# Bringing the kept residual x2 back from DRAM in four spaced quarters during the w_o stream, with the Vector engine's waits for each quarter

A Trainium2 kernel in raw Bass, reviewed for correctness before it was run.

## The reference

~~~python
import jax, jax.numpy as jnp
from jax import lax
import numpy as np
import math
D_MODEL = 2048
BATCH = 1
SEQ = 256
DEPTH = 1
GRID_W = 64
WIN_R = 8
WIN_C = 16
ATTN_HEADS = 8
HEAD_DIM = 128
D_ATTN = ATTN_HEADS * HEAD_DIM
D_CONV = D_MODEL // 2
CONV_WIDTH = 31
CONV_PAD = CONV_WIDTH // 2
D_FF = -(-8 * D_MODEL // (3 * 256)) * 256
EPS = 1e-6
IN_SPLITS = [D_ATTN, D_ATTN, D_ATTN, D_CONV, D_CONV, D_MODEL, D_MODEL]
N_IN = sum(IN_SPLITS)
def rms_norm(x, g):
    xf = x.astype(jnp.float32)
    y = xf * lax.rsqrt(jnp.mean(xf * xf, axis=-1, keepdims=True) + EPS) * g.astype(jnp.float32)
    return y.astype(x.dtype)
def layer_norm(x, g, b):
    xf = x.astype(jnp.float32)
    mu = jnp.mean(xf, axis=-1, keepdims=True)
    xc = xf - mu
    var = jnp.mean(xc * xc, axis=-1, keepdims=True)
    y = xc * lax.rsqrt(var + EPS) * g.astype(jnp.float32) + b.astype(jnp.float32)
    return y.astype(x.dtype)
def neighbourhood_attention(q, k, v, rpb):
    B, S, H, Dh = q.shape
    rows = S // GRID_W
    kr = min(WIN_R, rows)
    kc = min(WIN_C, GRID_W)
    qg = q.reshape(B, rows, GRID_W, H, Dh)
    kg = k.reshape(B, rows, GRID_W, H, Dh)
    vg = v.reshape(B, rows, GRID_W, H, Dh)
    col = jnp.arange(GRID_W)
    col_start = jnp.clip(col - kc // 2, 0, GRID_W - kc)
    col_idx = col_start[:, None] + jnp.arange(kc)[None, :]
    dc = col_idx - col[:, None]
    rpb_cols = rpb[:, :, dc + WIN_C - 1]
    scale = HEAD_DIM ** -0.5
    def one_row(r):
        r_start = jnp.clip(r - kr // 2, 0, rows - kr)
        kb = lax.dynamic_slice_in_dim(kg, r_start, kr, axis=1)
        vb = lax.dynamic_slice_in_dim(vg, r_start, kr, axis=1)
        kw = kb[:, :, col_idx]
        vw = vb[:, :, col_idx]
        qr = lax.dynamic_index_in_dim(qg, r, axis=1, keepdims=False)
        s = jnp.einsum('bwhd,biwjhd->bhwij', qr, kw).astype(jnp.float32) * scale
        dr = r_start + jnp.arange(kr) - r
        bias = jnp.transpose(rpb_cols[:, dr + WIN_R - 1], (0, 2, 1, 3))
        s = s + bias[None].astype(jnp.float32)
        p = jax.nn.softmax(s.reshape(B, H, GRID_W, kr * kc), axis=-1)
        p = p.reshape(B, H, GRID_W, kr, kc).astype(vw.dtype)
        return jnp.einsum('bhwij,biwjhd->bwhd', p, vw)
    out = lax.map(one_row, jnp.arange(rows))
    return jnp.transpose(out, (1, 0, 2, 3, 4)).reshape(B, S, H * Dh)
def conformer_conv(a, b, w_dw, b_dw, ln_g, ln_b, w_pw):
    z = a * jax.nn.sigmoid(b)
    z = lax.conv_general_dilated(
        z, w_dw[:, None, :].astype(z.dtype), window_strides=(1,),
        padding=[(CONV_PAD, CONV_PAD)],
        dimension_numbers=('NWC', 'WIO', 'NWC'),
        feature_group_count=z.shape[-1]) + b_dw
    z = layer_norm(z, ln_g, ln_b)
    z = jax.nn.silu(z)
    return z @ w_pw
def first_inputs(seed: int = 0) -> dict:
    key = jax.random.key(seed)
    ks = jax.random.split(key, 20)
    f32 = jnp.float32
    nrm = lambda k, shape, s: jax.random.normal(k, shape, f32) * s
    gain = lambda k, n: 1.0 + 0.05 * jax.random.normal(k, (DEPTH, n), f32)
    return {
        'x': jax.random.normal(ks[0], (BATCH, SEQ, D_MODEL), f32),
        'mix_pre_g': gain(ks[1], D_MODEL),
        'mix_post_g': gain(ks[2], D_MODEL),
        'w_in': nrm(ks[3], (DEPTH, D_MODEL, N_IN), D_MODEL ** -0.5),
        'rpb': nrm(ks[4], (DEPTH, ATTN_HEADS, 2 * WIN_R - 1, 2 * WIN_C - 1), 0.1),
        'w_attn_o': nrm(ks[5], (DEPTH, D_ATTN, D_MODEL), D_ATTN ** -0.5),
        'w_dw': nrm(ks[6], (DEPTH, CONV_WIDTH, D_CONV), CONV_WIDTH ** -0.5),
        'b_dw': nrm(ks[7], (DEPTH, D_CONV), 0.02),
        'conv_ln_g': gain(ks[8], D_CONV),
        'conv_ln_b': nrm(ks[9], (DEPTH, D_CONV), 0.02),
        'w_conv_o': nrm(ks[10], (DEPTH, D_CONV, D_MODEL), D_CONV ** -0.5),
        'w_out': nrm(ks[11], (DEPTH, D_MODEL, D_MODEL), D_MODEL ** -0.5),
        'ffn_pre_g': gain(ks[12], D_MODEL),
        'ffn_post_g': gain(ks[13], D_MODEL),
        'w_gate_up': nrm(ks[14], (DEPTH, D_MODEL, 2 * D_FF), D_MODEL ** -0.5),
        'w_down': nrm(ks[15], (DEPTH, D_FF, D_MODEL), D_FF ** -0.5),
    }
def first_block(x, mix_pre_g, mix_post_g, w_in, rpb, w_attn_o, w_dw, b_dw,
              conv_ln_g, conv_ln_b, w_conv_o, w_out, ffn_pre_g, ffn_post_g,
              w_gate_up, w_down):
    B, S, D = x.shape
    split_pts = list(np.cumsum(IN_SPLITS)[:-1])
    h = x
    for l in range(DEPTH):
        u = rms_norm(h, mix_pre_g[l])
        proj = u @ w_in[l]
        q, k, v, ca, cb, ga, gb = jnp.split(proj, split_pts, axis=-1)
        q = q.reshape(B, S, ATTN_HEADS, HEAD_DIM)
        k = k.reshape(B, S, ATTN_HEADS, HEAD_DIM)
        v = v.reshape(B, S, ATTN_HEADS, HEAD_DIM)
        y_attn = neighbourhood_attention(q, k, v, rpb[l]) @ w_attn_o[l]
        y_conv = conformer_conv(ca, cb, w_dw[l], b_dw[l], conv_ln_g[l],
                                conv_ln_b[l], w_conv_o[l])
        merged = jax.nn.sigmoid(ga) * y_attn + jax.nn.sigmoid(gb) * y_conv
        h = h + rms_norm(merged @ w_out[l], mix_post_g[l])
        u = rms_norm(h, ffn_pre_g[l])
        gate, up = jnp.split(u @ w_gate_up[l], 2, axis=-1)
        f = (jax.nn.silu(gate) * up) @ w_down[l]
        h = h + rms_norm(f, ffn_post_g[l])
    return h
DEPTH_2 = 2
SB_HEADS = 8
SB_HEAD_DIM = 128
SB_WIDTH = SB_HEADS * SB_HEAD_DIM
POOL_WINDOWS = (2, 4, 8, 16)
POOL_GROUPS = len(POOL_WINDOWS)
POOL_WIDTH = D_MODEL - SB_WIDTH
POOL_GROUP_DIM = POOL_WIDTH // POOL_GROUPS
MIX_WIDTH = SB_WIDTH + POOL_WIDTH
EVEN_IN = 4 * SB_WIDTH + 2 * POOL_WIDTH
BLOCK_Q = 128
RWKV_HEAD_DIM = 64
RWKV_HEADS = D_MODEL // RWKV_HEAD_DIM
DECAY_LORA = 96
ICLR_LORA = 96
GN_EPS = 64e-5
L2_EPS = 1e-12
LN_EPS = 1e-5
DEEPNORM_ALPHA = (2 * DEPTH_2) ** 0.25
DEEPNORM_BETA = (8 * DEPTH_2) ** -0.25
N_EVEN = (DEPTH_2 + 1) // 2
N_ODD = DEPTH_2 // 2
def layer_norm_2(x, g, b):
    xf = x.astype(jnp.float32)
    mean = jnp.mean(xf, axis=-1, keepdims=True)
    var = jnp.mean(jnp.square(xf - mean), axis=-1, keepdims=True)
    return ((xf - mean) * lax.rsqrt(var + LN_EPS) * g + b).astype(x.dtype)
def stick_breaking_attention(q, k, v):
    S = q.shape[2]
    scale = SB_HEAD_DIM ** -0.5
    outs = []
    for start in range(0, S, BLOCK_Q):
        end = start + BLOCK_Q
        qb = q[:, :, start:end].astype(jnp.float32)
        kb = k[:, :, :end].astype(jnp.float32)
        vb = v[:, :, :end]
        z = jnp.einsum('bhqd,bhkd->bhqk', qb, kb) * scale
        t_idx = start + jnp.arange(BLOCK_Q)[:, None]
        s_idx = jnp.arange(end)[None, :]
        causal = s_idx < t_idx
        log_keep = jnp.where(causal, jax.nn.log_sigmoid(-z), 0.0)
        later = lax.cumsum(log_keep, axis=3, reverse=True) - log_keep
        weights = jnp.where(causal, jnp.exp(jax.nn.log_sigmoid(z) + later), 0.0)
        outs.append(jnp.einsum('bhqk,bhkd->bhqd', weights.astype(vb.dtype), vb))
    return jnp.concatenate(outs, axis=2)
def multiscale_pool(u, w_pool, pool_scale):
    B_, S, _ = u.shape
    ug = u.reshape(B_, S, POOL_GROUPS, POOL_GROUP_DIM).astype(jnp.float32)
    c0 = jnp.concatenate([jnp.zeros_like(ug[:, :1]), jnp.cumsum(ug, axis=1)], axis=1)
    pos = jnp.arange(1, S + 1, dtype=jnp.float32)
    outs = []
    for g, w in enumerate(POOL_WINDOWS):
        cg = c0[:, :, g]
        lower = jnp.concatenate([jnp.zeros_like(cg[:, :w - 1]), cg[:, :S - w + 1]], axis=1)
        count = jnp.minimum(pos, float(w))[None, :, None]
        outs.append((cg[:, 1:] - lower) / count - ug[:, :, g])
    pooled = jnp.stack(outs, axis=2)
    mixed = jnp.einsum('bsgc,gcd->bsgd', pooled, w_pool.astype(jnp.float32))
    return (mixed.reshape(B_, S, POOL_WIDTH) * pool_scale).astype(u.dtype)
def even_layer(x, w_in, w_pool, pool_scale, w_out):
    B_, S, _ = x.shape
    h = x @ w_in
    q, k, v, g_a, u, g_b = jnp.split(
        h, [SB_WIDTH, 2 * SB_WIDTH, 3 * SB_WIDTH, 4 * SB_WIDTH, 4 * SB_WIDTH + POOL_WIDTH], axis=-1)
    def heads(t):
        return t.reshape(B_, S, SB_HEADS, SB_HEAD_DIM).transpose(0, 2, 1, 3)
    o_a = stick_breaking_attention(heads(q), heads(k), heads(v))
    o_a = o_a.transpose(0, 2, 1, 3).reshape(B_, S, SB_WIDTH)
    o_b = multiscale_pool(u, w_pool, pool_scale)
    mixed = jnp.concatenate([o_a * jax.nn.silu(g_a), o_b * jax.nn.silu(g_b)], axis=-1)
    return mixed @ w_out
def wkv7_scan(r, w, k, v, kk, a):
    B_, S, H, N = r.shape
    def step(state, inp):
        r_t, w_t, k_t, v_t, kk_t, a_t = inp
        sa = jnp.einsum('bhvk,bhk->bhv', state, -kk_t)
        state = (state * w_t[:, :, None, :]
                 + sa[..., None] * (kk_t * a_t)[:, :, None, :]
                 + v_t[..., None] * k_t[:, :, None, :])
        return state, jnp.einsum('bhvk,bhk->bhv', state, r_t)
    xs = (jnp.moveaxis(r, 1, 0), jnp.moveaxis(w, 1, 0), jnp.moveaxis(k, 1, 0),
          jnp.moveaxis(v, 1, 0), jnp.moveaxis(kk, 1, 0), jnp.moveaxis(a, 1, 0))
    state0 = jnp.zeros((B_, H, N, N), jnp.float32)
    _, out = lax.scan(step, state0, xs)
    return jnp.moveaxis(out, 0, 1)
def odd_layer(x, mu, w_r, w_k, w_v, w_g, w0, w1, w2, a0, a1, a2, k_k, k_a, r_k, gn_w, gn_b, w_o):
    B_, S, D = x.shape
    H, N = RWKV_HEADS, RWKV_HEAD_DIM
    f32 = jnp.float32
    x_prev = jnp.pad(x, ((0, 0), (1, 0), (0, 0)))[:, :S]
    xx = x_prev - x
    xr = x + xx * mu[0]
    xw = x + xx * mu[1]
    xk = x + xx * mu[2]
    xv = x + xx * mu[3]
    xa = x + xx * mu[4]
    xg = x + xx * mu[5]
    r = (xr @ w_r).astype(f32)
    k = (xk @ w_k).astype(f32)
    v = (xv @ w_v).astype(f32)
    g = (xg @ w_g).astype(f32)
    w_log = -jax.nn.softplus(-(w0 + jnp.tanh(xw @ w1) @ w2).astype(f32)) - 0.5
    decay = jnp.exp(-jnp.exp(w_log))
    a = jax.nn.sigmoid((a0 + (xa @ a1) @ a2).astype(f32))
    kk = (k * k_k).reshape(B_, S, H, N)
    kk = kk / jnp.maximum(jnp.sqrt(jnp.sum(kk * kk, axis=-1, keepdims=True)), L2_EPS)
    k = k * (1.0 + (a - 1.0) * k_a)
    r = r.reshape(B_, S, H, N)
    k = k.reshape(B_, S, H, N)
    v = v.reshape(B_, S, H, N)
    o = wkv7_scan(r, decay.reshape(B_, S, H, N), k, v, kk, a.reshape(B_, S, H, N))
    mean = jnp.mean(o, axis=-1, keepdims=True)
    var = jnp.mean(jnp.square(o - mean), axis=-1, keepdims=True)
    o = ((o - mean) * lax.rsqrt(var + GN_EPS)).reshape(B_, S, D) * gn_w + gn_b
    bonus = jnp.sum(r * k * r_k, axis=-1, keepdims=True) * v
    o = (o + bonus.reshape(B_, S, D)) * jax.nn.silu(g)
    return o.astype(x.dtype) @ w_o
def second_inputs(seed: int = 0) -> dict:
    key = jax.random.key(seed)
    ks = list(jax.random.split(key, 32))
    f32 = jnp.float32
    def nrm(i, shape, scale):
        return scale * jax.random.normal(ks[i], shape, f32)
    def unif(i, shape, lo, hi):
        return jax.random.uniform(ks[i], shape, f32, lo, hi)
    D = D_MODEL
    H, N = RWKV_HEADS, RWKV_HEAD_DIM
    return {
        'x': nrm(0, (BATCH, SEQ, D), 1.0),
        'ev_w_in': nrm(1, (N_EVEN, D, EVEN_IN), D ** -0.5),
        'ev_w_pool': nrm(2, (N_EVEN, POOL_GROUPS, POOL_GROUP_DIM, POOL_GROUP_DIM), POOL_GROUP_DIM ** -0.5),
        'ev_pool_scale': 1.0 + nrm(3, (N_EVEN, POOL_WIDTH), 0.1),
        'ev_w_out': nrm(4, (N_EVEN, MIX_WIDTH, D), DEEPNORM_BETA * MIX_WIDTH ** -0.5),
        'od_mu': unif(5, (N_ODD, 6, D), 0.0, 1.0),
        'od_w_r': nrm(6, (N_ODD, D, D), D ** -0.5),
        'od_w_k': nrm(7, (N_ODD, D, D), D ** -0.5),
        'od_w_v': nrm(8, (N_ODD, D, D), D ** -0.5),
        'od_w_g': nrm(9, (N_ODD, D, D), D ** -0.5),
        'od_w0': unif(10, (N_ODD, D), -6.0, 1.0),
        'od_w1': nrm(11, (N_ODD, D, DECAY_LORA), D ** -0.5),
        'od_w2': nrm(12, (N_ODD, DECAY_LORA, D), 0.5 * DECAY_LORA ** -0.5),
        'od_a0': nrm(13, (N_ODD, D), 0.1),
        'od_a1': nrm(14, (N_ODD, D, ICLR_LORA), D ** -0.5),
        'od_a2': nrm(15, (N_ODD, ICLR_LORA, D), 0.5 * ICLR_LORA ** -0.5),
        'od_k_k': 0.85 + nrm(16, (N_ODD, D), 0.05),
        'od_k_a': 1.0 + nrm(17, (N_ODD, D), 0.05),
        'od_r_k': nrm(18, (N_ODD, H, N), 0.1),
        'od_gn_w': 1.0 + nrm(19, (N_ODD, D), 0.05),
        'od_gn_b': nrm(20, (N_ODD, D), 0.02),
        'od_w_o': nrm(21, (N_ODD, D, D), DEEPNORM_BETA * D ** -0.5),
        'ln_g': 1.0 + nrm(22, (DEPTH_2, D), 0.02),
        'ln_b': nrm(23, (DEPTH_2, D), 0.02),
    }
def second_block(x, ev_w_in, ev_w_pool, ev_pool_scale, ev_w_out,
              od_mu, od_w_r, od_w_k, od_w_v, od_w_g, od_w0, od_w1, od_w2,
              od_a0, od_a1, od_a2, od_k_k, od_k_a, od_r_k, od_gn_w, od_gn_b, od_w_o,
              ln_g, ln_b):
    for layer in range(DEPTH_2):
        j = layer // 2
        if layer % 2 == 0:
            y = even_layer(x, ev_w_in[j], ev_w_pool[j], ev_pool_scale[j], ev_w_out[j])
        else:
            y = odd_layer(x, od_mu[j], od_w_r[j], od_w_k[j], od_w_v[j], od_w_g[j],
                          od_w0[j], od_w1[j], od_w2[j], od_a0[j], od_a1[j], od_a2[j],
                          od_k_k[j], od_k_a[j], od_r_k[j], od_gn_w[j], od_gn_b[j], od_w_o[j])
        x = layer_norm_2(DEEPNORM_ALPHA * x + y, ln_g[layer], ln_b[layer])
    return x
def setup_inputs(seed=0):
    out = dict(first_inputs(seed))
    for name, value in second_inputs(seed + 1).items():
        if name != "x":
            out[name + "_2"] = value
    return out
def reference(
    x, mix_pre_g, mix_post_g, w_in, rpb, w_attn_o, w_dw, b_dw, conv_ln_g, conv_ln_b, w_conv_o,
    w_out, ffn_pre_g, ffn_post_g, w_gate_up, w_down, ev_w_in_2, ev_w_pool_2, ev_pool_scale_2,
    ev_w_out_2, od_mu_2, od_w_r_2, od_w_k_2, od_w_v_2, od_w_g_2, od_w0_2, od_w1_2, od_w2_2,
    od_a0_2, od_a1_2, od_a2_2, od_k_k_2, od_k_a_2, od_r_k_2, od_gn_w_2, od_gn_b_2, od_w_o_2,
    ln_g_2, ln_b_2,
):
    x = first_block(
        x, mix_pre_g, mix_post_g, w_in, rpb, w_attn_o, w_dw, b_dw, conv_ln_g, conv_ln_b,
        w_conv_o, w_out, ffn_pre_g, ffn_post_g, w_gate_up, w_down,
    )
    return second_block(
        x, ev_w_in_2, ev_w_pool_2, ev_pool_scale_2, ev_w_out_2, od_mu_2, od_w_r_2, od_w_k_2,
        od_w_v_2, od_w_g_2, od_w0_2, od_w1_2, od_w2_2, od_a0_2, od_a1_2, od_a2_2, od_k_k_2,
        od_k_a_2, od_r_k_2, od_gn_w_2, od_gn_b_2, od_w_o_2, ln_g_2, ln_b_2,
    )
_drawn_inputs = setup_inputs
def setup_inputs(seed=0):
    import zlib
    import numpy as np
    out = dict(_drawn_inputs(seed))
    spreads = {}
    factors = {'conv_ln_b': 3.09,
     'od_w1_2': 8.0,
     'od_w2_2': 8.0,
     'od_a0_2': 7.508,
     'od_k_k_2': 30.801,
     'od_k_a_2': 5.575,
     'od_gn_w_2': 6.726,
     'od_gn_b_2': 25.154}
    for name, (base, spread) in spreads.items():
        noise = np.random.default_rng([zlib.crc32(name.encode()), seed]).standard_normal(out[name].shape)
        drawn = base * np.exp(spread * noise) if base else spread * noise
        out[name] = __import__('jax').numpy.asarray(drawn.astype(out[name].dtype))
    for name, factor in factors.items():
        out[name] = (out[name] * factor).astype(out[name].dtype)
    return out
~~~

## The kernel before

This version passed the check below.

Parts that the change does not touch are left out, as marked.

~~~python
from contextlib import ExitStack
import numpy as np
import concourse.bass as bass
from concourse import mybir
F32 = mybir.dt.float32
F32R = mybir.dt.float32r
ALU = mybir.AluOpType
ACT = mybir.ActivationFunctionType
AX = mybir.AxisListType
P = 128
NT = 256
DM = 2048
DT = 16
FF = 5632
HT = FF // P
EPS = 1e-6
LN_EPS = 1e-5
GN_EPS = 64e-5
ALPHA = 4.0 ** 0.25
SCALE = 128.0 ** -0.5
DECAY = float(np.exp(-0.5))
RING = 4
RAW = 3
LOOK = 4
BLK = 16384
VEC = {}
# ... lines 27 to 33 left out
NVEC = _at
CST = {}
# ... lines 36 to 41 left out
NCST = _at
WEIGHTS = {"w_in": (2048, 9216), "w_attn_o": (1024, 2048), "w_conv_o": (1024, 2048), "w_out": (2048, 2048),
# ... lines 44 to 46 left out
ORDER = [("w_in", [6, 8, 7, 9, 0, 2, 4, 1, 3, 5] + list(range(10, 18))), ("w_attn_o", list(range(4))),
# ... lines 48 to 52 left out
BY_TURNS = {"w_in": (0,), "w_out": (0,), "w_gate_up": (0,), "ev_w_in": (0,), "ev_w_out": (0,), "w_k": (0,),
            "w_v": (3,), "w_o": (0,)}
WHOLE = ("w_k", "w_r", "w_v")
# ... lines 56 to 70 left out
NU = len(UNITS)
KUS = {_n: WEIGHTS[_n][0] // 512 for _n in U0}
ENDS = {u: n for u, (n, k) in enumerate(UNITS) if k == KUS[SLABS[n][0]] - 1}
END = {n: u for u, n in ENDS.items()}
SOLO = range(N0["w_g"], N0["w_g"] + 8)
PAIR = [0 if n in SOLO[:7] else n % 2 for n in range(len(SLABS))]
HALF_V = N0["w_v"] + 4
# ... lines 78 to 86 left out
EMPTIED = _evacuations()
# ... lines 88 to 96 left out
MORE_RAW = 2
# ... lines 98 to 108 left out
LANDING = _landings()
OPEN = U1["w_g"] - 6
def _slots():
    held, slot, prior, split = [-1] * RING, [], [], []
    for u in range(NU):
        allowed = range(3) if W1 <= u < OPEN else range(RING)
        ahead = 2 if W1 - 1 <= u < OPEN else 3 if u in (0, OPEN) else RING
        while len(slot) < min(u + ahead, NU):
# ... lines 117 to 120 left out
            else:
                k = min(range(3) if W1 <= i and u < OPEN else allowed, key=lambda q: held[q])
                if held[k] >= u:
                    break
# ... lines 125 to 129 left out
SLOT, PRIOR, SPLIT = _slots()
# ... lines 131 to 134 left out
TAKES = {"job": 6, "norm": 3}
def _chains():
# ... lines 137 to 145 left out
    while alive:
        for k in range(3):
# ... lines 148 to 158 left out
            need = [("job", c, 2 * g), ("job", c, 2 * g + 1)] if kind == "norm" else [("job", c - 1, g)] if c else []
            if left[k] == TAKES[kind] and not ended.issuperset(need):
                turns.append(None)
                continue
# ... lines 163 to 170 left out
CHAIN, TURNS = _chains()
LAST_JOB = [max(n for n, item in enumerate(CHAIN[k]) if item[0] == "job") for k in range(3)]
# ... lines 173 to 189 left out
BASE, STATE, OUTS, BONUS, NORMED = _counts_of_chains()
def _plan():
    i, e, k = U0["w_in"], U0["ev_w_in"], U0["w_k"]
    rows = [("scale1", i, 6, 1), ("bias", i + 3, 1, 1), ("bias", i + 8, 1, 1), ("conv", i + 15, 121, 1),
# ... lines 194 to 202 left out
            ("halves", k + 89, 7, 1), ("halves", k + 95, 1, 2),
            ("g_back", U1["w_g"] - 9, 1, 1), ("gate", U1["w_g"] - 5, 1, 1), ("gate", U1["w_g"] - 4, 3, 2), ("gate", U1["w_g"] - 1, 1, 1), ("gate", U0["w_o"], 1, 2), ("centre2", U0["w_o"] + 25, 7, 1)]
    at = [[] for _ in range(NU)]
    for task, first, units, n in rows:
# ... lines 207 to 209 left out
PLAN = _plan()
ROUNDS = 6
EARLY = (U0["w_gate_up"], U0["ev_w_in"])
GATED = (U1["w_g"] - 3, U1["w_g"] - 2, U0["w_o"])
SUMMED = {"p1": 0, "p2": 6, "l1": 0, "l2": 8}
SEMS = """vec xc0 xc1 xc2 xc3 cst bias raw0 raw1 raw2 raw3 raw4 hi lo unit lh ev eva val dr0 dr1 dr2 dr3 th tl
# ... lines 216 to 218 left out
l1_st l1_m l1_y l1_s l1_sq l1_q l1_t l1_u x1 omu lora0 lora1 keep part mixd mixh mixl lo_part lo_rest lo_pe lo_h lo_w lo_b
kk_a kk_pe kk_mx kk_n kk dec_d dec_a dec_g sv_pe sv_dve sv_act sv_sol nd ns td back kb0 kb1 vb gb0 gb1 gb2 xb
zero sq_sum y_sum jp0 jp1 jp2 ja0 ja1 ja2 jd0 jd1 jd2 jg0 jg1 jg2 go oy_h oy_l kp l2_st l2_m l2_y l2_s l2_sq l2_q l2_t l2_u x2 out""".split()
def build_block(nc, d, out):
    ctx = ExitStack()
    with ctx:
        s = {n: ctx.enter_context(nc.semaphore("s_" + n)) for n in SEMS}
# ... lines 226 to 229 left out
        def at(name, addr, shape, dt=F32):
            size = 4 * int(np.prod(shape[1:]))
            assert base <= addr and addr + size <= limit, (name, addr, size)
            return nc.alloc_sbuf_tensor_at(name, shape, dt, offset=addr)[:]
        def blk(name, b, off, shape, dt=F32):
            return at(name, base + b * BLK + off, shape, dt)
        ctx.enter_context(nc.sbuf_tensor("fence", [P, (limit - base) // 4], F32))
# ... lines 237 to 256 left out
        MISC = bump[0]
# ... lines 258 to 262 left out
        GP = [ctx.enter_context(nc.psum_tensor(f"GP{i}", [P, 2, 2, 256], F32))[:] for i in range(2)]
        SB = [ctx.enter_context(nc.psum_tensor(f"SB{i}", [P, 512], F32))[:] for i in range(4)]
# ... lines 265 to 320 left out
        PC = vec[:, o + 96:o + 160].rearrange("p (i c) -> p i c", c=4)
# ... lines 322 to 332 left out
        BKW = blk("BKW", 3, 0, [P, 64, 2, 64])
        be, ka = BKW[:, :, 0, :], BKW[:, :, 1, :]
        X = blk("X", 7, 0, [P, 64, 64])
# ... lines 336 to 342 left out
        TMP = [blk(f"tmp{i}", 8, 4096 * i, [P, 4, 256]) for i in range(4)]
        TQ = [at(f"tq{i}", ring0 + 4096 * i, [P, 4, 256]) for i in range(RAW)]
        x2 = blk("x2", 2, 0, [P, DT, NT])
        oyB, oyH, oyL = both("oyB", 3, DT)
        y2 = blk("y2", 0, 0, [P, DT, NT])
        sq5 = blk("sq5", 8, 0, [P, DT, NT])
        ysum2 = blk("ysum2", 7, 0, [P, 2, NT])
        def scratch(name, shape):
            return nc.dram_tensor(name, shape, F32, kind="Internal").ap()
        x_dram, v_dram, g_dram = (scratch(n, (P, DT, NT)) for n in ("x_keep", "v_keep", "g_keep"))
        nd, xd = (scratch(n, (2, 64, 2, 32, 32)) for n in ("n_blocks", "x_blocks"))
        td = scratch("t_blocks", (2, 64, 32, 32))
# ... lines 355 to 360 left out
        for pa, pb, pc in places:
            sets.append(dict(
                M34=pa[:, 0:512].rearrange("p (j h t) -> p j h t", j=4, h=2),
                M2=pa[:, 512:1024].rearrange("p (j h t) -> p j h t", j=4, h=2),
                BK=pb[:, 0:512].rearrange("p (j s) -> p j s", j=4),
                UV=pb[:, 512:1024].rearrange("p (j h t) -> p j h t", j=4, h=2),
# ... lines 367 to 375 left out
        def turns_behind(u):
            t0 = 8 * (u - U0["w_g"])
            return [3 * ((t + 1) * ROUNDS // 32 - t * ROUNDS // 32) for t in range(t0, t0 + 8)]
        def turn_at(u):
            return 3 * (8 * (u - U0["w_g"]) * ROUNDS // 32)
        def two(n, h):
            return GP[PAIR[n]][:, :, h]
        def tile_range(u, first):
            return range(min(2 * u + 5, DT + 1) if u else first, min(2 * u + 7, DT + 1))
        def sync_program(e):
# ... lines 386 to 388 left out
            x_chunk(0)
            for i, (n, ku) in enumerate(UNITS):
                name, sl = SLABS[n]
                if W0 <= i < WS:
                    e.wait_ge(s["unit"], PRIOR[i] + 1)
                    to, done = dw[(i - W0) % 8], s[f"dr{(i - W0) // 2 % 4}"]
                else:
# ... lines 396 to 411 left out
            for lo, hi in ((0, 4), (4, 8), (8, 12), (12, 14), (14, 16)):
                e.wait_ge(s["x2"], hi)
                e.dma_start(out[:, lo:hi, :], x2[:, lo:hi, :]).then_inc(s["out"], 16)
            e.wait_ge(s["out"], 80)
        def scalar_program(e):
            def split(u):
                for i in range(SPLIT[u - 1] if u else 0, SPLIT[u]):
# ... lines 419 to 423 left out
                    if PRIOR[i] >= 0:
                        e.wait_ge(s["unit"], PRIOR[i] + 1)
                    if SLOT[i] == RING - 1 and PRIOR[i] < W1 <= i:
                        e.wait_ge(s["jp2"], BASE[2][-1][0])
                        e.wait_ge(s["jd2"], BASE[2][-1][2])
# ... lines 429 to 439 left out
            def side(u):
                for n, task in enumerate(PLAN[u]):
                    if n == 1 and u in GATED:
                        split(u)
                    if task in tasks:
                        next(tasks[task], None)
            def stream(name, empty=None, tiles=None, turn=None, late=None):
                for u in range(U0[name], U1[name]):
                    if U0[name] not in EARLY and u not in GATED:
                        split(u)
                    if tiles and u < U0[name] + 9:
                        tiles(u - U0[name])
                    elif U0[name] in EARLY:
# ... lines 453 to 460 left out
                    if turn:
                        for t in range(before_last, before_last + turns_behind(u)[7]):
                            turn(t)
                    if late and u in ENDS:
                        late(ENDS[u], ENDS[u] - N0[name])
                    side(u)
# ... lines 467 to 469 left out
            def low(n, o):
                e.wait_ge(s["unit"], END[n] + 1)
                e.copy(o, two(n, 1)).then_inc(s["lh"], 1)
            def scale1():
# ... lines 474 to 583 left out
            def u2_tile(i):
                if i < DT:
                    if i == 0:
                        e.wait_ge(s["unit"], U1["w_out"])
                    e.wait_ge(s["h1"], i + 1)
                    e.activation(u2H[:, i, :], x[:, i, :], ACT.Copy, scale=V("g_fpre", i)).then_inc(s["th"], 1)
# ... lines 590 to 625 left out
            def x_tile(i):
                if i < DT:
                    if i == 0:
                        e.wait_ge(s["unit"], U1["w_down"])
                    e.wait_ge(s["h2"], i + 1)
                    e.copy(xH[:, i, :], x[:, i, :]).then_inc(s["th"], 1)
# ... lines 632 to 677 left out
            def empty_ln(key, y, part):
                def empty(n, sl, j):
                    if key == "l2" and j == 0:
                        for k in range(3):
                            e.wait_ge(s[f"jp{k}"], BASE[k][-1][0])
# ... lines 683 to 719 left out
            def mix(m, which, to, free):
                if free:
                    e.wait_ge(s["unit"], free)
                for p in range(8):
                    part(m, which, p, to)
# ... lines 725 to 733 left out
            def halves():
                for r in range(9):
                    if r < 8:
                        e.wait_ge(s["unit"], W1 - 8 + 2 * (r // 2) + 2)
                        e.wait_ge(s["mixd"], 48 + 2 * r + 2)
                        e.copy(yH[:, 2 * r:2 * r + 2, :], xr[:, 2 * r:2 * r + 2, :]).then_inc(s["mixh"], 1)
# ... lines 740 to 756 left out
            def lora2():
                for j, bname in enumerate(("w0", "a0")):
                    for i in range(0, DT, 2):
                        n = 8 * j + i // 2
# ... lines 761 to 811 left out
            def empty_k(n, sl, j):
                e.wait_ge(s["unit"], END[n] + 1)
                e.copy(ka[:, 8 * j:8 * j + 8, :].rearrange("p (c k) t -> p c k t", c=2),
                       two(n, 0).rearrange("p c (k t) -> p c k t", k=4)).then_inc(s["eva"], 1)
            def idle(n, sl, j):
                pass
            def empty_v(n, sl, j):
# ... lines 819 to 824 left out
                if not is_whole(n):
                    low(n, o)
                    return
                e.wait_ge(s["unit"], END[n] + 1)
                e.copy(o, two(n, 0)).then_inc(s["eva"], 1)
            def empty_g(n, sl, j):
# ... lines 831 to 840 left out
            def job(k, n, c, g):
# ... lines 842 to 854 left out
                e.wait_ge(s[f"jp{k}"], p0 + 6)
                for h, b in enumerate((b0, b1)):
                    e.copy(t_["UV"][0:64, :, h, :], by_job(b[0:64, 0:256])).then_inc(s[f"ja{k}"], 1)
                yield
# ... lines 859 to 874 left out
            def chain(k):
                for n, (kind, c, g) in enumerate(CHAIN[k]):
                    yield from (job if kind == "job" else norm)(k, n, c, g)
            def turn(t):
                if t < len(TURNS) and TURNS[t] is not None:
                    next(chains[TURNS[t]])
            def gate():
# ... lines 882 to 886 left out
            tasks = {"scale1": scale1(), "attention0": attention(0), "attention1": attention(1),
                     "conv_norm": conv_norm(), "scale2": scale2(), "sticks0": sticks(0), "sticks1": sticks(1),
                     "pool_mix": pool_mix(), "centre1": centre("l1", y1, sq4), "centre2": centre("l2", y2, sq5),
                     "mix1": mix(1, 0, xr, 0), "mix2": mix(2, 3, xk, U1["w_k"]),
                     "mix3": mix(3, 5, xr, U1["w_r"]), "parts_v": parts_v(), "halves": halves(), "lora1": lora1(), "lora2": lora2(),
                     "kk": kk(), "decay": decay(), "solve": solve(), "gate": gate()}
            chains = [chain(k) for k in range(3)]
# ... lines 894 to 916 left out
            stream("w_v", empty_v)
            stream("w_g", empty_g, turn=turn, late=silu_g)
            stream("w_o", empty_ln("l2", y2, stage))
            norm_head("l2", y2, sq5)
            for i in range(0, DT, 2):
                norm_pair("l2", 1, i, y2, x2, "x2")
        def vector_program(e):
            def tt(o, a, b, op):
# ... lines 925 to 950 left out
            def stream(name, empty, tiles=None, turn=None, behind=None):
                for u in range(U0[name], U1[name]):
                    if U0[name] not in EARLY and u not in GATED:
                        split(u)
                    if tiles and u < U0[name] + 9:
                        tiles(u - U0[name])
                    elif U0[name] in EARLY:
# ... lines 958 to 965 left out
                    if turn:
                        for t in range(before_last, before_last + turns_behind(u)[7]):
                            turn(t)
                    if behind and u - 1 in ENDS and ENDS[u - 1] >= N0[name]:
                        behind(ENDS[u - 1] - N0[name])
                    side(u)
# ... lines 972 to 1211 left out
                    e.memset(pw[q], 0.0).then_inc(s["pw"], 1)
                e.wait_ge(s["cnt"], 16)
                for g in range(4):
                    us = pu[:, 2 * g:2 * g + 2, :]
                    emptied(N0["ev_w_in"] + 16 + g)
                    src = us
                    for j in range(g + 1):
                        k = 1 << j
                        e.wait_ge(s["pw"], n)
                        tt(pw[j % 2][:, :, 16:272], src[:, :, 16:272], src[:, :, 16 - k:272 - k], ALU.add).then_inc(s["pw"], 1)
                        src = pw[j % 2]
                        n += 1
                        yield
                    e.wait_ge(s["pw"], n)
                    tt(pf, src[:, :, 16:32], rep(cnt[:, g, :], 2), ALU.mult).then_inc(s["pw"], 1)
                    e.wait_ge(s["pw"], n + 1)
                    tt(pf, pf, us[:, :, 16:32], ALU.subtract).then_inc(s["pw"], 1)
                    e.wait_ge(s["pw"], n + 2)
                    stt(us[:, :, 16:272], src[:, :, 16:272], 1.0 / (2 << g), us[:, :, 16:272],
                        ALU.mult, ALU.subtract).then_inc(s["pw"], 1)
                    e.wait_ge(s["pw"], n + 3)
                    e.tensor_copy(us[:, :, 16:32], pf).then_inc(s["pw"], 1)
                    n += 4
                    yield
            def pool_mix():
                yield
                for g in range(4):
                    yield
                    e.wait_ge(s["silu"], 22 + 5 + g)
                    e.wait_ge(s["pp"], g + 1)
                    for m in range(2):
                        j = 2 * g + m
                        if j:
                            e.wait_ge(s["pmx_l"], j)
                        stt(pm, SB[3][:, 256 * m:256 * m + 256], V("pool_s", j), sbg[:, j, :],
                            ALU.mult, ALU.mult).then_inc(s["pm"], 1)
                        e.wait_ge(s["pmx_h"], j + 1)
                        tt(xmL[:, 8 + j, :], pm, xmH[:, 8 + j, :].bitcast(F32), ALU.subtract).then_inc(s["pmx_l"], 1)
                    yield
            def empty_ln(key, y, outx, part, total):
                def empty(n, sl, j):
                    q = slice(2 * j, 2 * j + 2)
                    if j < 6:
                        high(n, y[:, q, :])
                        emptied(n)
                        if key == "l2" and j == 0:
                            e.wait_ge(s["xb"], 16)
                        stt(y[:, q, :], outx[:, q, :], ALPHA, y[:, q, :], ALU.mult, ALU.add).then_inc(s[key + "_s"], 1)
                        if j:
                            e.wait_ge(s[key + "_s"], j + 1)
                            if j > 1:
                                e.wait_ge(s["y_sum"], SUMMED[key] + j - 1)
                            tt(total, total if j > 1 else y[:, 0:2, :], y[:, q, :], ALU.add).then_inc(s["y_sum"], 1)
                    else:
                        e.wait_ge(s[key + "_y"], 1)
                        e.wait_ge(s["lh"], HALVED[n])
                        tt(y[:, q, :], y[:, q, :], two(n, 0), ALU.add).then_inc(s["ev"], 1)
                        emptied(n)
                        tt(y[:, q, :], y[:, q, :], part, ALU.add).then_inc(s[key + "_s"], 1)
                return empty
            def centre(key, y, outx, sqb):
                e.wait_ge(s[key + "_m"], 1)
                stt(y[:, 12:16, :], outx[:, 12:16, :], ALPHA, rep(rsA, 4), ALU.mult, ALU.subtract).then_inc(s[key + "_y"], 1)
                yield
                e.wait_ge(s[key + "_s"], 6)
                for q in range(3):
                    qs = slice(4 * q, 4 * q + 4)
                    tt(y[:, qs, :], y[:, qs, :], rep(rsA, 4), ALU.subtract).then_inc(s[key + "_y"], 1)
                    yield
                for q in (1, 2):
                    e.wait_ge(s[key + "_sq"], q + 1)
                    if q > 1:
                        e.wait_ge(s["y_sum"], SUMMED[key] + 6)
                    tt(sqb[:, 0:4, :], sqb[:, 0:4, :], sqb[:, 4 * q:4 * q + 4, :], ALU.add).then_inc(s["y_sum"], 1)
                e.wait_ge(s["y_sum"], SUMMED[key] + 7)
                tt(sqb[:, 0:2, :], sqb[:, 0:2, :], sqb[:, 2:4, :], ALU.add).then_inc(s["y_sum"], 1)
                yield
                yield
            def norm_head(key):
                e.wait_ge(s[key + "_m"], 2)
                tt(rsA, rsU, rsU, ALU.mult).then_inc(s[key + "_t"], 1)
                e.wait_ge(s[key + "_q"], 3)
                e.wait_ge(s[key + "_t"], 1)
                stt(rsB, SB[1][:, 0:256], 1.0 / DM, rsA, ALU.mult, ALU.subtract).then_inc(s[key + "_t"], 1)
                e.wait_ge(s[key + "_m"], 4)
                tt(rsA, rsU, rsB, ALU.mult).then_inc(s[key + "_t"], 1)
                e.wait_ge(s[key + "_t"], 3)
            def norm_pair(key, i, y):
                q = slice(i, i + 2)
                tt(y[:, q, :], y[:, q, :], rep(rsB, 2), ALU.mult).then_inc(s[key + "_u"], 1)
                e.wait_ge(s[key + "_u"], i + 1)
                tt(y[:, q, :], y[:, q, :], rep(rsA, 2), ALU.subtract).then_inc(s[key + "_u"], 1)
            def rest(m, which, p, to):
                for i in (2 * p, 2 * p + 1):
                    e.wait_ge(s["part"], 16 * m + i + 1)
                    stt(to[:, i, 1:256], x[:, i, 0:255], V("mu", 16 * which + i), to[:, i, 1:256],
                        ALU.mult, ALU.add).then_inc(s["mixd"], 1)
            def mix(m, which, to):
                for p in range(8):
                    rest(m, which, p, to)
                    yield
            def parts_v():
                for q in range(4):
                    qs = slice(4 * q, 4 * q + 4)
                    e.wait_ge(s["unit"], WS - 4 + q + 1)
                    e.wait_ge(s["th"], 48 + q + 1)
                    tt(xvL[:, qs, :], xk[:, qs, :], xvH[:, qs, :].bitcast(F32), ALU.subtract).then_inc(s["tl"], 1)
                    yield
# ... lines 1320 to 1326 left out
            def zero():
                e.wait_ge(s["unit"], W1 - 4)
                e.memset(sets[0]["M2"], 0.0).then_inc(s["zero"], 1)
                e.memset(sets[0]["UV"], 0.0).then_inc(s["zero"], 1)
                yield
                e.wait_ge(s["unit"], W1 - 2)
                e.memset(sets[1]["M2"], 0.0).then_inc(s["zero"], 1)
                yield
# ... lines 1335 to 1427 left out
            def empty_r(n, sl, j):
                e.wait_ge(s["dec_d"], 14 * (j // 2) + 13)
                e.wait_ge(s["unit"], END[n] + 1)
                q = rh[:, 2 * j:2 * j + 2, :]
                tt(q, q, two(n, 0), ALU.mult).then_inc(s["ev"], 1)
# ... lines 1433 to 1437 left out
            def job(k, n, c, g):
# ... lines 1439 to 1442 left out
                e.wait_ge(s[f"jp{k}"], p0 + 1)
                for h, b in enumerate((b0, b1)):
                    tt(t_["M34"][:, :, h, :], by_job(b[:, 0:256]), rep(C("incl"), 4), ALU.mult).then_inc(s[f"jd{k}"], 1)
                    tt(t_["M2"][up, :, h, :], by_job(b[up, 256:512]), rep(C("strict")[up], 4), ALU.mult).then_inc(s[f"jd{k}"], 1)
# ... lines 1447 to 1483 left out
            def chain(k):
                for n, (kind, c, g) in enumerate(CHAIN[k]):
                    yield from (job if kind == "job" else norm)(k, n, c, g)
            def turn(t):
                if t < len(TURNS) and TURNS[t] is not None:
                    next(chains[TURNS[t]])
            def gate():
                yield
                for i in range(9):
                    q, b = slice(2 * i, 2 * i + 2), slice(2 * i - 2, 2 * i)
                    if i < 8:
                        if i % 4 == 0:
                            for c in range(4):
                                k, count = NORMED[c, i // 4]
                                e.wait_ge(s[f"jd{k}"], count)
                        if i < 6 and i % 2 == 0:
                            e.wait_ge(s[f"gb{i // 2}"], 16)
                        if i > 5:
# ... lines 1502 to 1507 left out
            tasks = {"scale1": scale1(), "bias": bias_task(), "conv": conv(), "attention0": attention(0),
                     "attention1": attention(1), "conv_norm": conv_norm(), "scale2": scale2(), "sticks0": sticks(0),
                     "sticks1": sticks(1), "pool_windows": pool_windows(), "pool_mix": pool_mix(),
                     "centre1": centre("l1", y1, x, sq4), "centre2": centre("l2", y2, x2, sq5),
                     "mix1": mix(1, 0, xr), "mix2": mix(2, 3, xk), "mix3": mix(3, 5, xr), "parts_v": parts_v(),
                     "halves": halves(), "zero": zero(), "lora1": lora1(), "kk": kk(), "decay": decay(), "solve": solve(), "gate": gate()}
# ... lines 1514 to 1525 left out
            split(U0["ev_w_in"])
            e.wait_ge(s["unit"], U1["w_down"])
            e.memset(pu, 0.0).then_inc(s["filled"], 1)
            post_rs("p2")
# ... lines 1530 to 1540 left out
            stream("w_v", empty_v)
            e.wait_ge(s["unit"], W1)
            e.memset(sets[1]["UV"], 0.0).then_inc(s["zero"], 1)
            e.memset(sets[2]["M2"], 0.0).then_inc(s["zero"], 1)
            e.memset(sets[2]["UV"], 0.0).then_inc(s["zero"], 1)
            stream("w_g", empty_g, turn=turn)
            stream("w_o", empty_ln("l2", y2, x2, stage, ysum2))
            norm_head("l2")
            for i in range(0, DT, 2):
                norm_pair("l2", i, y2)
        def gpsimd_program(e):
            def side(u):
# ... lines 1553 to 1555 left out
            def stream(name, empty=None, tiles=None, turn=None):
                for u in range(U0[name], U1[name]):
                    if tiles and u < U0[name] + 9:
                        tiles(u - U0[name])
                    if turn:
                        for t in range(turn_at(u), turn_at(u) + sum(turns_behind(u))):
                            turn(t)
                    if u in ENDS and empty:
                        n = ENDS[u]
                        empty(n, n - N0[name])
# ... lines 1566 to 1636 left out
                    e.wait_ge(s[f"jp{k}"], p0)
                else:
                    e.wait_ge(s["ev"], EMPTIED[N0["w_r"] + 7][1])
                    e.wait_ge(s["zero"], 6)
                e.tensor_tensor(t_["U0"], rh[:, ps_, cs], ka[:, 16 * g + c:16 * g + 16:4, :], ALU.mult).then_inc(s[f"jg{k}"], 1)
                e.wait_ge(s[f"jg{k}"], g0 + 1)
                e.tensor_tensor(t_["U0"], t_["U0"], V("r_k", 4 * g, 4).unsqueeze(2).to_broadcast([P, 4, 64]),
                                ALU.mult).then_inc(s[f"jg{k}"], 1)
                for _ in range(6):
                    yield
            def norm(k, n, c, h):
                for _ in range(3):
                    yield
            def g_back():
                for g in range(3):
                    k = [k for k in range(3) if ("job", 3, g) in CHAIN[k]][0]
                    e.wait_ge(s[f"jp{k}"], BASE[k][CHAIN[k].index(("job", 3, g)) + 1][0])
                    for b in range(2):
                        e.wait_ge(s[f"kb{b}"], 48 + 16 * (g + 1))
                    e.dma_start(gv[:, 4 * g:4 * g + 4, :], g_dram[:, 4 * g:4 * g + 4, :]).then_inc(s[f"gb{g}"], 16)
                yield
            def chain(k):
                for n, (kind, c, g) in enumerate(CHAIN[k]):
                    yield from (job if kind == "job" else norm)(k, n, c, g)
            def turn(t):
                if t < len(TURNS) and TURNS[t] is not None:
                    next(chains[TURNS[t]])
            tasks = {"bias": bias_task(), "pool_mix": pool_mix(), "decay": decay(), "solve": solve(), "g_back": g_back()}
            chains = [chain(k) for k in range(3)]
            e.wait_ge(s["xc1"], 16)
            e.dma_start(cst, d["cst"]).then_inc(s["cst"], 16)
            stream("w_in")
            e.wait_ge(s["unit"], U1["w_down"])
            e.dma_start(cnt, d["cnt"]).then_inc(s["cnt"], 16)
            stream("ev_w_in")
            e.wait_ge(s["unit"], U1["ev_w_out"])
            for j, (n1, n2) in enumerate((("w1", "w2"), ("a1", "a2"))):
                e.dma_start(lw[j][0], d[n1]).then_inc(s[f"lora{j}"], 16)
                e.dma_start(lw[j][1], d[n2]).then_inc(s[f"lora{j}"], 16)
            e.wait_ge(s["x1"], DT)
            e.dma_start(x_dram, x).then_inc(s["keep"], 16)
            stream("w_k")
            stream("w_r")
            stream("w_v", empty_v)
            stream("w_g", empty_g, turn=turn)
            e.wait_ge(s["unit"], U1["w_g"])
            e.dma_start(x2, x_dram).then_inc(s["xb"], 16)
        def tensor_program(e):
            def mm(o, l, r, start, stop):
                return e.matmul(o, l, r, start=start, stop=stop, skip_group_check=True)
            def turned(o, i):
                n = i.shape[0]
                return e.transpose(o, i, C("ident")[0:n, 0:n])
            def stat(o, tiles, start, stop):
                for i, t_ in enumerate(tiles):
                    ins = mm(o, C("ones"), t_, start and i == 0, stop and i == len(tiles) - 1)
                return ins
            def side(u):
                for task in PLAN[u]:
                    if task in tasks:
                        next(tasks[task], None)
            def emptied(n):
                key, count = EMPTIED[n]
                e.wait_ge(s[key], count)
            def stream(name, xb, ready, turn=None, behind=None, start=0):
                first, last = N0[name] + start, N0[name] + WEIGHTS[name][1] // 256
                for u in range(U0[name] + start * KUS[name], U1[name]):
                    n, ku = UNITS[u]
                    ps = GP[PAIR[n]]
                    before = [m for m in range(n) if PAIR[m] == PAIR[n]]
                    if ku == 0 and n == N0["w_g"] + 7:
                        e.wait_ge(s["ja2"], BASE[2][-1][1])
                        e.wait_ge(s["jd2"], BASE[2][-1][2])
                    elif ku == 0 and before:
                        emptied(before[-1])
                    e.wait_ge(s["lo"], NTH[u] + 1)
                    behind_tile = turns_behind(u) if turn else None
                    t = turn_at(u) if turn else 0
                    for k in range(4):
                        kt = 4 * ku + k
                        if n == first:
                            ready(kt)
                        for c in range(2):
                            l = wL[SLOT[u]][:, k, c * P:(c + 1) * P]
                            mm(ps[:, c, 0, :], l, xb[:, 0, kt, :], kt == 0, False)
                        for c in range(2):
                            h = wH[SLOT[u]][:, k, c * P:(c + 1) * P]
                            ins = mm(ps[:, c], h, xb[:, :, kt, :], False, kt == 4 * KUS[name] - 1)
                            if k == 3 and c == 1:
                                ins.then_inc(s["unit"], 1)
                            if turn:
                                for _ in range(behind_tile[2 * k + c]):
                                    turn(t)
                                    t += 1
                    if behind and u - 2 in ENDS and ENDS[u - 2] >= first:
                        behind(ENDS[u - 2] - first)
                    side(u)
                if behind:
                    kept_busy(4, cst, SB[3])
                    for n in (last - 2, last - 1):
                        if END[n] > U1[name] - 3:
                            behind(n - first)
            def stream_whole(name, x_, ready, slabs=8):
                for u in range(U0[name], U0[name] + slabs * KUS[name]):
# ... lines 1741 to 1745 left out
                    for k in range(4):
# ... lines 1747 to 1749 left out
                        for c in range(2):
                            ins = mm(GP[PAIR[n]][:, c, 0, :], dw[(u - W0) % 8][:, k, c * P:(c + 1) * P], x_[:, kt, :],
                                     kt == 0, kt == DT - 1)
                    ins.then_inc(s["unit"], 1)
                    side(u)
            def ready_in(sem, first=0):
# ... lines 1756 to 1979 left out
            def job(k, n, c, g):
# ... lines 1981 to 1991 left out
                for j in range(4):
                    for h, b in enumerate((b0, b1)):
                        ins = mm(b.rearrange("p (w j t) -> p w j t", w=2, j=4)[:, :, j, :],
                                 both_[half(h), 4 * (4 * g + j) + c, :], wide[half(h), 5:7, 4 * g + j, cs], True, True)
# ... lines 1996 to 2021 left out
                for j in range(4):
                    for h in range(2):
                        ins = mm(b1[half(h), 64 * j:64 * j + 64], M2[:, j, h, :], UV[:, j, h, :], j == 0 and not c, True)
                ins.then_inc(jp, 1)
                yield
                e.wait_ge(ja, a0 + 3)
                e.wait_ge(jd, d0 + 5)
                for j in range(4):
                    for h, b in enumerate((b0, b1)):
                        ins = mm(b[0:64, 64 * j:64 * j + 64], X[half(h), 16 * g + 4 * j + c, :], U0_[half(h), j, :], True, True)
                ins.then_inc(jp, 1)
# ... lines 2033 to 2038 left out
                for j in range(4):
                    for h in range(2):
                        ins = mm(b0[half(h), 64 * j:64 * j + 64], UV[:, j, h, :], M34[:, j, h, :], j == 0 and not c, True)
                ins.then_inc(jp, 1)
                if c < 3:
# ... lines 2044 to 2062 left out
            def chain(k):
                for n, (kind, c, g) in enumerate(CHAIN[k]):
                    yield from (job if kind == "job" else norm)(k, n, c, g)
            def turn(t):
                if t < len(TURNS) and TURNS[t] is not None:
                    next(chains[TURNS[t]])
            def ready_fours(sem, first):
# ... lines 2070 to 2091 left out
            tasks = {"scale1": scale(squ, SB[0][:, 0:256], "1", False), "attention0": attention(0),
                     "attention1": attention(1), "conv_norm": conv_norm(),
                     "scale2": scale(sq2, SB[1][:, 0:256], "2", True), "sticks0": sticks(0), "sticks1": sticks(1),
                     "pool_mix": pool_mix(), "centre1": centre("l1", y1, sq4), "centre2": centre("l2", y2, sq5),
                     "lora1": lora1(), "lora2": lora2(), "kk": kk(), "solve": solve()}
            chains = [chain(k) for k in range(3)]
# ... lines 2098 to 2117 left out
            emptied(N0["w_v"] + 7)
            stream("w_g", yB, ready_mix, turn=turn)
            stream("w_o", oyB, ready_gated, behind=ln_sum("l2", ysum2))
            norm_head("l2", y2, sq5)
        block = ctx.enter_context(nc.Block())
        @block.sync
# ... lines 2124 to 2179 left out
def _layout(a):
# ... lines 2181 to 2195 left out
    for name, src in (("w_in", "w_in"), ("w_attn_o", "w_attn_o"), ("w_conv_o", "w_conv_o"),
                      ("w_out", "w_out"), ("w_gate_up", "w_gate_up"), ("w_down", "w_down"),
                      ("ev_w_in", "ev_w_in_2"), ("ev_w_out", "ev_w_out_2"), ("w_r", "od_w_r_2"),
                      ("w_k", "od_w_k_2"), ("w_v", "od_w_v_2"), ("w_g", "od_w_g_2"), ("w_o", "od_w_o_2")):
        m[name] = _pack(a[src][0])
    for n in ("w1", "a1"):
# ... lines 2202 to 2205 left out
def kernel(**inputs):
# ... lines 2207 to 2211 left out
    for name, a in arrays.items():
        d[name] = nc.dram_tensor(name + "_dram", a.shape, mybir.dt.from_np(a.dtype), kind="ExternalInput").ap()
    out = nc.dram_tensor("out_dram", (P, DT, NT), F32, kind="ExternalOutput").ap()
# ... lines 2215 to 2219 left out
~~~

## The change

The residual kept in `x_dram` used to return to `x2` as one 2 MiB DMA at the end of `w_g`, where it competes with the weight stream at the start of `w_o`. The change cuts it into four pieces of four tiles each and paces them by the `unit` count, so that each piece arrives shortly before it is needed. The Vector engine then waits only for the quarter that its next slab reads, and `centre` waits for the last one. Results should be unchanged.

~~~diff
--- before.py
+++ after.py
@@ -1253,10 +1253,10 @@
                     q = slice(2 * j, 2 * j + 2)
                     if j < 6:
                         high(n, y[:, q, :])
                         emptied(n)
-                        if key == "l2" and j == 0:
-                            e.wait_ge(s["xb"], 16)
+                        if key == "l2" and j % 2 == 0:
+                            e.wait_ge(s["xb"], 16 * (j // 2 + 1))
                         stt(y[:, q, :], outx[:, q, :], ALPHA, y[:, q, :], ALU.mult, ALU.add).then_inc(s[key + "_s"], 1)
                         if j:
                             e.wait_ge(s[key + "_s"], j + 1)
                             if j > 1:
@@ -1270,8 +1270,10 @@
                         tt(y[:, q, :], y[:, q, :], part, ALU.add).then_inc(s[key + "_s"], 1)
                 return empty
             def centre(key, y, outx, sqb):
                 e.wait_ge(s[key + "_m"], 1)
+                if key == "l2":
+                    e.wait_ge(s["xb"], 64)
                 stt(y[:, 12:16, :], outx[:, 12:16, :], ALPHA, rep(rsA, 4), ALU.mult, ALU.subtract).then_inc(s[key + "_y"], 1)
                 yield
                 e.wait_ge(s[key + "_s"], 6)
                 for q in range(3):
@@ -1678,10 +1680,11 @@
             stream("w_k")
             stream("w_r")
             stream("w_v", empty_v)
             stream("w_g", empty_g, turn=turn)
-            e.wait_ge(s["unit"], U1["w_g"])
-            e.dma_start(x2, x_dram).then_inc(s["xb"], 16)
+            for q, later in enumerate((1, 4, 9, 14)):
+                e.wait_ge(s["unit"], U0["w_o"] + later)
+                e.dma_start(x2[:, 4 * q:4 * q + 4, :], x_dram[:, 4 * q:4 * q + 4, :]).then_inc(s["xb"], 16)
         def tensor_program(e):
             def mm(o, l, r, start, stop):
                 return e.matmul(o, l, r, start=start, stop=stop, skip_group_check=True)
             def turned(o, i):
~~~

## The check

The check is the build for the chip, then a run in the instruction-level simulator with its race detector on. The run must end, and the outputs must be finite and agree with the reference within bounds. The ways it can end:

A. it passes
B. a data race: two accesses to the same memory (SBUF, PSUM or DRAM) that nothing orders, a PSUM bank conflict among them
C. a semaphore race: a wait that different increments can meet, or an increment or clear that is not ordered with a wait and can change what the wait sees
D. deadlock or hang: instructions wait on each other for ever, whether the build finds the cycle, the simulator stops, or the run times out
E. NaN or inf turns up in an output or on the way
F. wrong values: finite, but they differ from the reference by more than the check allows
G. a read of memory that was never written or still holds another tile's data, or an access out of bounds
H. the build refuses the kernel: no space, an operand or instruction that the hardware rules do not allow, or a check of the builder such as low-precision accumulation
I. the chip stops the program with an error

## The review, before the run

**Destination reuse.** `x2` fills block 2 exactly: 16 × 256 × 4 = 16384 bytes per partition. The old transfer could start at `unit >= U1["w_g"]`. The new ones start at `U0["w_o"] + 1`, `+4`, `+9` and `+14`, all later. Whatever lived in block 2 was already free, so no new write hazard appears. `x_dram` is still written long before.

**Slices.** Quarter q holds tiles 4q to 4q+3. `empty_ln` reads tiles 2j and 2j+1, so j = 0,1 need q0, j = 2,3 need q1, and j = 4,5 need q2. `centre` reads tiles 12:16, which is q3. The thresholds 16, 32, 48 and 64 name the right quarters, and odd j is covered by the preceding even j. Shapes match on both sides. Key `l1` is untouched by either condition.

**Later writers of `x2`.** Scalar's `norm_pair("l2", 1, i, y2, x2, "x2")` follows the Vector engine's `centre` and its normalisation. Vector has passed `xb >= 64` by then, so all four DMAs have landed.

**Deadlock.** `w_o` has 8 slabs of 4 units. From slab 1 on, slab j completes at `unit = U0 + 4j + 4`.
- Slab 3 needs slab 1 emptied, and Vector does that after `xb >= 16`. That piece was issued at U0+1.
- Slab 5 needs Vector past 32, whose last piece is issued at U0+4.
- Slab 7 needs Vector past 48, issued at U0+9.
- The last piece, at U0+14, needs only two units of slab 3. `centre2` starts at U0+25.

Every issue point precedes the work that depends on it, so there is no cycle. GpSimd has nothing left to do after this loop.

**The semaphore `xb`.** This is the place that deserves the least trust. Before, it had one DMA and one wait. Now four DMAs each do `.then_inc(s["xb"], 16)`, and Vector waits at the intermediate values 16, 32 and 48. The GpSimd loop waits only on `unit` between issues. It never waits for the earlier piece's `xb` count.

Vector's wait for 16 comes after `high(n, ...)` and `emptied(n)` of slab 0, so the PE has already reached U0+4. That is exactly the issue condition of the second piece.

The PE may go further. Slab 2 needs only slab 0 emptied, and by program order that evacuation precedes the `xb` wait. `unit` can therefore reach U0+9 and release the third piece as well. Only the fourth piece is ordered behind the first wait, because slab 3 needs slab 1's evacuation.

So up to three DMAs can be adding to `xb` while Vector waits for 16. The Trainium skill's page "DMA: Bandwidth & Descriptors" says that a DMA's 16 is made of separate increments by the engines. It also says that two DMAs in flight on one semaphore can fill a count before the first has landed, and that one queue does not order their completions. Nine increments of q0 and seven of q1 make 16 while part of `x2[:, 0:4, :]` is missing.

The waits at 32 and 48 have the same defect: q2 can be in flight for the first, and q3 for the second. Only 64 is unambiguous, as it needs every increment.

Neighbouring code keeps the discipline that is missing here. `g_back` gives its three DMAs `gb0`, `gb1` and `gb2`. The five `out` DMAs share one semaphore but are waited for only at the full 80.

Spacing by `unit` makes q0 likely to land first in simulated time, so the values may well be right. It is pacing rather than ordering, and a race detector should object to it. The main way to pass is that the detector treats DMAs of one queue as completing in order.

**Numerics and PSUM.** The operations and banks are unchanged.

A 0.20, B 0.06, C 0.68, D 0.01, E 0.01, F 0.01, G 0.01, H 0.01, I 0.01

Forecast: C

## The result

The version failed with a semaphore race.

~~~text
SemaphoreRace: DVE (I-10951) waits for semaphore $225 s_xb >= 16, which can be met by Pool (I-11262) (incremented it to 16) and also by Pool (I-11264) (incremented it to 32): on hardware the wait may pass after either.
~~~

## The repair

A later version passed the same check. Against the failing version:

~~~diff
--- before.py
+++ after.py
@@ -1677,18 +1677,20 @@
                 e.dma_start(lw[j][1], d[n2]).then_inc(s[f"lora{j}"], 16)
             e.wait_ge(s["x1"], DT)
             e.dma_start(x_dram, x).then_inc(s["keep"], 16)
             stream("w_k")
             stream("w_r")
             stream("w_v", empty_v)
             stream("w_g", empty_g, turn=turn)
             for q, later in enumerate((1, 4, 9, 14)):
                 e.wait_ge(s["unit"], U0["w_o"] + later)
+                if q:
+                    e.wait_ge(s["xb"], 16 * q)
                 e.dma_start(x2[:, 4 * q:4 * q + 4, :], x_dram[:, 4 * q:4 * q + 4, :]).then_inc(s["xb"], 16)
         def tensor_program(e):
             def mm(o, l, r, start, stop):
                 return e.matmul(o, l, r, start=start, stop=stop, skip_group_check=True)
             def turned(o, i):
                 n = i.shape[0]
                 return e.transpose(o, i, C("ident")[0:n, 0:n])
             def stat(o, tiles, start, stop):
                 for i, t_ in enumerate(tiles):
~~~

## Why

**The fault.** Four transfers share one semaphore in GpSimd's loop, and nothing in that loop orders their completions:

`e.wait_ge(s["unit"], U0["w_o"] + later)`
`e.dma_start(x2[:, 4 * q:4 * q + 4, :], x_dram[:, 4 * q:4 * q + 4, :]).then_inc(s["xb"], 16)`

The loop waits on `unit`, which counts the Tensor engine's progress. It never waits for the earlier transfer to land. The Vector engine then waits for intermediate totals:

`if key == "l2" and j % 2 == 0:`
`e.wait_ge(s["xb"], 16 * (j // 2 + 1))`

The thresholds fit the slices: 16 stands for tiles 0 to 3, 32 for 4 to 7, 48 for 8 to 11, and `centre` uses 64. They identify a slice only if the transfers land one after another.

**How the message arises.** The tool names the wait `s_xb >= 16`, so this is `j == 0`. The two Pool instructions that take `s_xb` to 16 and 32 are the first two transfers of the loop, because no other printed line increments `xb`.

- The first transfer may be issued at `unit >= U0["w_o"] + 1`.
- The second may be issued at `U0["w_o"] + 4`. Slab 0 of `w_o` takes four units, so the count at its end is at least that.
- The Vector engine reaches its wait after `high(n, y[:, q, :])` and `emptied(n)` for that same slab.

So the second transfer can already be in flight when the wait for 16 is evaluated. Sixteen increments may then include some from the second transfer while part of the first is missing. The old version had one transfer and one threshold, so its 16 was unambiguous.

**The repair.** These lines remove the fault:

`if q:`
`e.wait_ge(s["xb"], 16 * q)`

Transfer q is issued only after all q earlier ones have given their full counts. When the Vector engine sees 16, only the first transfer can have contributed, since the second needs that same 16 to start. The same holds for 32 and 48.

This is a cure and not a silencing, because it puts a real order between each completion and the next issue. It adds no cycle: the added wait is for GpSimd's own earlier transfers, which are already issued when it waits. The version passed the check.

The slices, the issue points 1, 4, 9 and 14, the Vector engine's thresholds and `centre`'s wait for 64 are unchanged by the repair, so none of them had to change. One semaphore per transfer, as `g_back` does with `gb0` to `gb2`, would also remove the ambiguity; not run.

**Not settled.** The message reports only the wait for 16. Whether 32 and 48 would have been reported too is not shown, though the unrepaired loop has the same form there. No output of the failing version is shown, so whether its values came out right in the simulator is unknown.

## On a chip

It could do harm on a chip: the `stt` for slab 0 could read part of `x2[:, 0:4, :]` before it has landed and add stale bytes as the residual, with no error. This rests on the Trainium skill's page "DMA: Bandwidth & Descriptors", which says each DMA's 16 arrives as separate increments from its engines and reports stale partitions on trn2 when two DMAs in flight shared a semaphore. How often the spacing by `unit` would hide it here is not shown.

## The review in hindsight

The review chose the right letter and named the exact wait. The deciding step was to compare two conditions: "the PE has already reached U0+4. That is exactly the issue condition of the second piece." It had already noted that GpSimd "never waits for the earlier piece's `xb` count". The tool names that same pair, the increments to 16 and to 32.

One step went further than its own argument shows. "`unit` can therefore reach U0+9 and release the third piece as well" weighs only the PSUM evacuation of slab 0. The Tensor engine also waits at every unit with `e.wait_ge(s["lo"], NTH[u] + 1)`. The Vector engine takes part in `split(u)`, and the ring has four slots (`RING = 4`). Whether a Vector engine stopped at the `xb` wait has prepared the units needed to reach U0+9 was not weighed. Much of that code is left out, so the claim of three transfers in flight is neither shown nor refuted. The forecast did not depend on it, since two transfers are enough. The review's formula for the end of slab j is not shown either: `BY_TURNS` names `w_o`, and the lines that build `UNITS` are left out. Slab 0 cannot end before `U0["w_o"] + 4`, and the argument needs no more than that.

## What to carry to other kernels

When one DMA is split into several, recheck every wait on its semaphore: an intermediate multiple of 16 identifies a piece only if no later piece can be in flight before that piece and the earlier ones have landed. Pacing issues by another engine's progress does not by itself order DMA completions, even from one queue. To remove this ambiguity, wait for the full count of every earlier piece before issuing the next, as the passing version does, or give each piece its own semaphore, or wait only for the full total; then check that the changed waits close no cycle.
